# Low-part key operands and the correction matmul in the differential-attention scores

A Trainium2 kernel in Tile, reviewed for correctness before it was run.

## The reference

~~~python
import math
import jax, jax.numpy as jnp
from jax import lax
import numpy as np
D_MODEL = 2048
BATCH = 1
SEQ = 512
DEPTH = 1
CHUNK = 64
Q_BLOCK = 128
EPS = 1e-6
A_WIDTH = D_MODEL // 2
A_HEAD_DIM = 128
A_HEADS = A_WIDTH // A_HEAD_DIM
B_WIDTH = D_MODEL // 2
B_HEADS = 8
B_VDIM = B_WIDTH // B_HEADS
B_QKDIM = B_VDIM // 2
SPLIT_SIZES = [A_WIDTH, A_WIDTH, A_WIDTH, A_WIDTH,
               B_WIDTH, B_WIDTH, B_WIDTH, B_WIDTH,
               D_MODEL, D_MODEL]
N_IN = sum(SPLIT_SIZES)
kernel_name = "hgrn2_diffattn_gated_hybrid"
def rms_norm(x, gain):
    xf = x.astype(jnp.float32)
    y = xf * lax.rsqrt(jnp.mean(xf * xf, axis=-1, keepdims=True) + EPS)
    return (y * gain.astype(jnp.float32)).astype(x.dtype)
def hgrn2_mixer(q, f_logit, inp, lb, out_gain):
    Bsz, T, _ = q.shape
    n = T // CHUNK
    f32 = jnp.float32
    z = f_logit.astype(f32)
    lbf = lb.astype(f32)
    q = jax.nn.silu(q.astype(f32))
    log_f = jnp.log(lbf + (1.0 - lbf) * jax.nn.sigmoid(z))
    k = (1.0 - lbf) * jax.nn.sigmoid(-z)
    v = inp.astype(f32)
    def split(t):
        return t.reshape(Bsz, n, CHUNK, A_HEADS, A_HEAD_DIM).transpose(1, 0, 3, 2, 4)
    causal = jnp.tril(jnp.ones((CHUNK, CHUNK), dtype=bool))
    def step(S, xs):
        qc, kc, vc, lfc = xs
        b = jnp.cumsum(lfc, axis=2)
        diff = b[:, :, :, None, :] - b[:, :, None, :, :]
        decay = jnp.where(causal[None, None, :, :, None],
                          jnp.exp(jnp.minimum(diff, 0.0)), 0.0)
        scores = jnp.einsum('bhtd,bhsd,bhtsd->bhts', qc, kc, decay)
        intra = jnp.einsum('bhts,bhsv->bhtv', scores, vc)
        inter = jnp.einsum('bhtd,bhdv->bhtv', qc * jnp.exp(b), S)
        b_last = b[:, :, -1:, :]
        k_dec = kc * jnp.exp(b_last - b)
        S_new = S * jnp.exp(b_last[:, :, 0, :, None]) + jnp.einsum('bhsd,bhsv->bhdv', k_dec, vc)
        return S_new, intra + inter
    S0 = jnp.zeros((Bsz, A_HEADS, A_HEAD_DIM, A_HEAD_DIM), f32)
    _, out = lax.scan(step, S0, (split(q), split(k), split(v), split(log_f)))
    out = out.transpose(1, 0, 3, 2, 4).reshape(Bsz, T, A_HEADS, A_HEAD_DIM)
    out = rms_norm(out, out_gain)
    return out.reshape(Bsz, T, A_WIDTH)
def diff_attention(q, k, v, q_gain, k_gain, lam_vecs, subln_gain, lambda_init):
    Bsz, T, _ = q.shape
    f32 = jnp.float32
    q = rms_norm(q.reshape(Bsz, T, B_HEADS, 2, B_QKDIM), q_gain).astype(f32)
    k = rms_norm(k.reshape(Bsz, T, B_HEADS, 2, B_QKDIM), k_gain).astype(f32)
    q = q.transpose(0, 2, 1, 3, 4)
    k = k.transpose(0, 2, 1, 3, 4)
    v = v.astype(f32).reshape(Bsz, T, B_HEADS, B_VDIM).transpose(0, 2, 1, 3)
    lv = lam_vecs.astype(f32)
    lam = (jnp.exp(jnp.sum(lv[0] * lv[1])) - jnp.exp(jnp.sum(lv[2] * lv[3])) + lambda_init)
    slopes = jnp.exp2(-8.0 * (jnp.arange(B_HEADS, dtype=f32) + 1.0) / B_HEADS)
    scale = B_QKDIM ** -0.5
    outs = []
    for blk in range(T // Q_BLOCK):
        q0 = blk * Q_BLOCK
        kend = q0 + Q_BLOCK
        qb = q[:, :, q0:kend]
        kb = k[:, :, :kend]
        s = jnp.einsum('bhqcd,bhkcd->bhcqk', qb, kb) * scale
        tq = q0 + jnp.arange(Q_BLOCK)
        tk = jnp.arange(kend)
        dist = jnp.abs(tq[:, None] - tk[None, :]).astype(f32)
        allowed = (tk[None, :] // CHUNK) <= (tq[:, None] // CHUNK)
        s = s - (slopes[:, None, None] * dist)[None, :, None]
        s = jnp.where(allowed[None, None, None], s, -jnp.inf)
        p = jax.nn.softmax(s, axis=-1)
        w = p[:, :, 0] - lam * p[:, :, 1]
        outs.append(jnp.einsum('bhqk,bhkv->bhqv', w, v[:, :, :kend]))
    o = jnp.concatenate(outs, axis=2)
    o = rms_norm(o, subln_gain) * (1.0 - lambda_init)
    return o.transpose(0, 2, 1, 3).reshape(Bsz, T, B_WIDTH)
def setup_inputs(seed: int = 0) -> dict:
    key = jax.random.key(seed)
    ks = jax.random.split(key, 12)
    f32 = jnp.float32
    nrm = lambda k, s, sc: jax.random.normal(k, s, f32) * sc
    return {
        "x": nrm(ks[0], (BATCH, SEQ, D_MODEL), 1.0),
        "norm_w": 1.0 + nrm(ks[1], (DEPTH, D_MODEL), 0.02),
        "w_in": nrm(ks[2], (DEPTH, D_MODEL, N_IN), D_MODEL ** -0.5),
        "a_lower_bound": nrm(ks[3], (DEPTH + 1, A_WIDTH), 0.1),
        "a_out_norm": 1.0 + nrm(ks[4], (DEPTH, A_HEAD_DIM), 0.02),
        "b_q_norm": 1.0 + nrm(ks[5], (DEPTH, B_QKDIM), 0.02),
        "b_k_norm": 1.0 + nrm(ks[6], (DEPTH, B_QKDIM), 0.02),
        "b_lambda": nrm(ks[7], (DEPTH, 4, B_QKDIM), 0.1),
        "b_subln": 1.0 + nrm(ks[8], (DEPTH, B_VDIM), 0.02),
        "w_branch_a": nrm(ks[9], (DEPTH, A_WIDTH, D_MODEL), A_WIDTH ** -0.5),
        "w_branch_b": nrm(ks[10], (DEPTH, B_WIDTH, D_MODEL), B_WIDTH ** -0.5),
        "w_out": nrm(ks[11], (DEPTH, D_MODEL, D_MODEL), D_MODEL ** -0.5),
    }
def reference(x, norm_w, w_in, a_lower_bound, a_out_norm, b_q_norm, b_k_norm,
              b_lambda, b_subln, w_branch_a, w_branch_b, w_out):
    split_idx = [int(v) for v in np.cumsum(SPLIT_SIZES)[:-1]]
    lb_all = jnp.cumsum(jax.nn.softmax(a_lower_bound.astype(jnp.float32), axis=0), axis=0)
    for l in range(DEPTH):
        h = rms_norm(x, norm_w[l])
        proj = jnp.einsum('btd,dn->btn', h, w_in[l])
        (a_q, a_f, a_i, a_g, b_q, b_k, b_v, b_g,
         gate_a, gate_b) = jnp.split(proj, split_idx, axis=-1)
        ya = hgrn2_mixer(a_q, a_f, a_i, lb_all[l], a_out_norm[l]).astype(x.dtype) * jax.nn.silu(a_g)
        lambda_init = 0.8 - 0.6 * math.exp(-0.3 * l)
        yb = diff_attention(b_q, b_k, b_v, b_q_norm[l], b_k_norm[l], b_lambda[l],
                            b_subln[l], lambda_init).astype(x.dtype) * jax.nn.silu(b_g)
        ya = jnp.einsum('btw,wd->btd', ya, w_branch_a[l])
        yb = jnp.einsum('btw,wd->btd', yb, w_branch_b[l])
        mixed = jax.nn.sigmoid(gate_a) * ya + jax.nn.sigmoid(gate_b) * yb
        x = x + jnp.einsum('btd,de->bte', mixed, w_out[l])
    return x
_drawn_inputs = setup_inputs
def setup_inputs(seed=0):
    import zlib
    import numpy as np
    out = dict(_drawn_inputs(seed))
    spreads = {}
    factors = {'norm_w': 4.162,
     'a_lower_bound': 8.0,
     'a_out_norm': 8.0,
     'b_q_norm': 8.0,
     'b_k_norm': 8.0,
     'b_subln': 8.0}
    for name, (base, spread) in spreads.items():
        noise = np.random.default_rng([zlib.crc32(name.encode()), seed]).standard_normal(out[name].shape)
        drawn = base * np.exp(spread * noise) if base else spread * noise
        out[name] = __import__('jax').numpy.asarray(drawn.astype(out[name].dtype))
    for name, factor in factors.items():
        out[name] = (out[name] * factor).astype(out[name].dtype)
    return out
~~~

## The kernel before

This version passed the check below.

~~~python
import math
from collections import deque
from contextlib import ExitStack
import concourse.bass as bass
import concourse.tile as tile
from concourse import mybir
from concourse.masks import make_identity
from concourse._compat import with_exitstack
F32 = mybir.dt.float32
F32R = mybir.dt.float32r
U8 = mybir.dt.uint8
AF = mybir.ActivationFunctionType
ALU = mybir.AluOpType
AX = mybir.AxisListType
P = 128
T = 512
NT = T // P
D = 2048
NK = D // P
WA = 1024
NWA = WA // P
HEADS = 8
QK = 64
EPS = 1e-6
LAM0 = 0.8 - 0.6 * math.exp(0.0)
BIG = 1e30
KC = 2
NSLOT = 49
PRIO = 3000
LEVELS = (2, 8, 32)
C_NW = 0
C_LB = 16
C_AG = 32
C_QG = 33
C_KG = 34
C_SG = 35
C_LAM = 36
N_SMALL = C_LAM + 4 * QK
class Slots:
    def __init__(self, pool, n):
        self.pool, self.free, self.count = pool, deque(range(n)), 0
    def get(self, dt=F32, shape=(P, T)):
        i = self.free.popleft()
        self.count += 1
        t = self.pool.tile(list(shape), dt, name=f"s{i}_{self.count}", tag=f"s{i}")
        return t, i
    def put(self, *slots):
        for _, i in slots:
            self.free.append(i)
@with_exitstack
def hybrid_block(ctx: ExitStack, tc: tile.TileContext, xT, w_in, w_a, w_b, w_out,
                 smalls, cbase, cmask, outT):
    nc = tc.nc
    MUL, ADD, SUB = ALU.mult, ALU.add, ALU.subtract
    const = ctx.enter_context(tc.tile_pool(name="const", bufs=1))
    wpool = ctx.enter_context(tc.tile_pool(name="wpool", bufs=3))
    spool = ctx.enter_context(tc.tile_pool(name="spool", bufs=1))
    small = ctx.enter_context(tc.tile_pool(name="small", bufs=4))
    qmp = ctx.enter_context(tc.tile_pool(name="qmp", bufs=2))
    ps_acc = ctx.enter_context(tc.tile_pool(name="ps_acc", bufs=4, space=bass.MemoryType.PSUM))
    ps_mix = ctx.enter_context(tc.tile_pool(name="ps_mix", bufs=4, space=bass.MemoryType.PSUM))
    slots = Slots(spool, NSLOT)
    def acc_tile():
        return ps_acc.tile([P, T], F32, name="acc", tag="acc")
    def mix_tile():
        return ps_mix.tile([P, T], F32, name="mix", tag="mix")
    sm = const.tile([P, N_SMALL], F32, name="sm")
    nc.scalar.dma_start(out=sm[:, 0:C_LAM], in_=smalls[:, 0:C_LAM])
    ident = const.tile([P, P], F32, name="ident")
    make_identity(nc, ident)
    ones = const.tile([P, P], F32, name="ones")
    nc.vector.memset(ones, 1.0)
    mhalf = const.tile([P, 8], F32, name="mhalf")
    nc.vector.memset(mhalf, -0.5)
    warm = const.tile([P, 1], F32, name="warm")
    nc.scalar.activation(out=warm, in_=ones[:, 0:1], func=AF.Exp)
    masks_s = slots.get(U8, (P, 4, 384))
    masks = masks_s[0]
    def load_masks():
        for i in range(4):
            mi = slots.get(mybir.dt.int32)
            nc.sync.dma_start(out=mi[0][:, 0:384], in_=cmask[:, i, :])
            nc.gpsimd.tensor_copy(out=masks[:, i, :], in_=mi[0][:, 0:384])
            slots.put(mi)
    h_hi = [const.tile([P, T], F32R, name=f"hh{k}") for k in range(NK)]
    h_lo = [const.tile([P, T], F32R, name=f"hl{k}") for k in range(NK)]
    xacc_s = slots.get()
    xacc = xacc_s[0]
    rstd_t = const.tile([P, NT], F32, name="rstd_t")
    rstdB = const.tile([P, T], F32, name="rstdB")
    def load_h(k, xs):
        sq = slots.get()
        x_t = xs[0]
        nw = sm[:, C_NW + k:C_NW + k + 1]
        nc.scalar.activation(out=h_hi[k], in_=x_t, func=AF.Copy, scale=nw)
        nc.vector.scalar_tensor_tensor(out=h_lo[k], in0=x_t, scalar=nw, in1=h_hi[k].bitcast(F32),
                                       op0=MUL, op1=SUB)
        if k == 0:
            nc.scalar.activation(out=xacc, in_=x_t, func=AF.Square)
        else:
            nc.scalar.activation(out=sq[0], in_=x_t, func=AF.Square)
            nc.gpsimd.tensor_tensor(out=xacc, in0=xacc, in1=sq[0], op=ADD)
        slots.put(xs, sq)
    def make_rstd():
        ps = mix_tile()
        for i in range(NT):
            nc.tensor.matmul(ps[:, i:i + 1], lhsT=xacc[:, i * P:(i + 1) * P], rhs=ones[:, 0:1],
                             start=True, stop=True)
        nc.vector.tensor_scalar(out=rstd_t, in0=ps[:, 0:NT], scalar1=1.0 / D, scalar2=EPS, op0=MUL, op1=ADD)
        nc.gpsimd.tensor_tensor(out=rstd_t, in0=rstd_t, in1=mhalf[:, 0:NT], op=ALU.pow)
        ps2 = mix_tile()
        dg = slots.get()
        for i in range(NT):
            nc.vector.tensor_scalar(out=dg[0][:, i * P:(i + 1) * P], in0=ident,
                                    scalar1=rstd_t[:, i:i + 1], scalar2=None, op0=MUL)
            nc.tensor.matmul(ps2[:, i * P:(i + 1) * P], lhsT=ones, rhs=dg[0][:, i * P:(i + 1) * P],
                             start=True, stop=True)
        nc.vector.tensor_copy(out=rstdB, in_=ps2)
        slots.put(dg, xacc_s)
    later = []
    def gemm(wsrc, nk, a_hi, a_lo, stationary_w, evac, before=None, after=None):
        accs = [acc_tile() for _ in range(4)]
        nb = nk // KC
        for kb in range(nb):
            if kb == 1:
                while later:
                    later.pop(0)()
            raw = wpool.tile([P, KC, T], F32, name="raw", tag="raw", bufs=2)
            whi = wpool.tile([P, KC, T], F32R, name="whi", tag="whi")
            wlo = wpool.tile([P, KC, T], F32R, name="wlo", tag="wlo")
            if before is not None:
                before(kb, wsrc(raw, kb))
            else:
                for dst, src in wsrc(raw, kb):
                    nc.sync.dma_start(out=dst, in_=src)
            with tc.high_priority(offset=PRIO):
                step = 1 if before is not None and kb == 0 else KC
                for c in range(0, KC, step):
                    cs = slice(c, c + step)
                    nc.scalar.activation(out=whi[:, cs, :], in_=raw[:, cs, :], func=AF.Copy)
                    nc.vector.tensor_tensor(out=wlo[:, cs, :], in0=raw[:, cs, :], in1=whi[:, cs, :].bitcast(F32),
                                            op=SUB)
            if after is not None and kb == nb - 1:
                with tc.high_priority(offset=PRIO):
                    after()
            for j in range(4):
                for c in range(KC):
                    k = kb * KC + c
                    js = slice(j * P, (j + 1) * P)
                    if stationary_w:
                        prods = ((whi[:, c, js], a_hi[k]), (whi[:, c, js], a_lo[k]), (wlo[:, c, js], a_hi[k]))
                    else:
                        prods = ((a_hi[k][:, js], whi[:, c, :]), (a_hi[k][:, js], wlo[:, c, :]),
                                 (a_lo[k][:, js], whi[:, c, :]))
                    for n, (l, r) in enumerate(prods):
                        nc.tensor.matmul(accs[j], lhsT=l, rhs=r, start=(k == 0 and n == 0),
                                         stop=(k == nk - 1 and n == 2))
                if kb == nb - 1:
                    with tc.high_priority(offset=PRIO):
                        evac(j, accs[j])
    def cols(w, c0):
        def src(raw, kb):
            rows = w[kb * KC * P:(kb + 1) * KC * P, c0:c0 + T].rearrange("(c p) n -> p c n", p=P)
            return [(raw, rows)]
        return src
    def two_cols(w, c0, c1):
        def src(raw, kb):
            r = []
            for i, c in enumerate((c0, c1)):
                rows = w[kb * KC * P:(kb + 1) * KC * P, c:c + T // 2].rearrange("(c p) n -> p c n", p=P)
                r.append((raw[:, :, i * (T // 2):(i + 1) * (T // 2)], rows))
            return r
        return src
    def evac_rows(tiles):
        def evac(j, acc):
            s = slots.get()
            nc.scalar.activation(out=s[0], in_=acc, func=AF.Copy, scale=rstd_t[:, j:j + 1])
            tiles.append(s)
        return evac
    def evac_cols(tiles):
        def evac(j, acc):
            s = slots.get()
            nc.vector.tensor_tensor(out=s[0], in0=acc, in1=rstdB, op=MUL)
            tiles.append(s)
        return evac
    def silu(aps):
        n = aps[0].shape[1]
        sg = [slots.get() for _ in aps]
        for a, g in zip(aps, sg):
            nc.scalar.activation(out=g[0][:, 0:n], in_=a, func=AF.Sigmoid)
        for a, g in zip(aps, sg):
            nc.vector.tensor_tensor(out=a, in0=a, in1=g[0][:, 0:n], op=MUL)
        slots.put(*sg)
    def finish(o, gates, gain, rz, dest):
        sq = slots.get()
        ss = small.tile([P, NT], F32, name="ss", tag="ss")
        rr = small.tile([P, NT], F32, name="rr", tag="rr")
        nc.scalar.activation(out=sq[0], in_=o, func=AF.Square)
        nc.vector.tensor_reduce(out=ss, in_=sq[0].rearrange("p (i v) -> p i v", i=NT), axis=AX.X, op=ADD)
        if rz is None:
            nc.vector.tensor_scalar(out=ss, in0=ss, scalar1=1.0 / P, scalar2=EPS, op0=MUL, op1=ADD)
            nc.gpsimd.tensor_tensor(out=rr, in0=ss, in1=mhalf[:, 0:NT], op=ALU.pow)
        else:
            nc.vector.tensor_tensor(out=ss, in0=ss, in1=rz, op=MUL)
            nc.vector.tensor_tensor(out=ss, in0=ss, in1=rz, op=MUL)
            nc.vector.tensor_scalar(out=ss, in0=ss, scalar1=1.0 / P, scalar2=EPS, op0=MUL, op1=ADD)
            nc.gpsimd.tensor_tensor(out=rr, in0=ss, in1=mhalf[:, 0:NT], op=ALU.pow)
            nc.vector.tensor_tensor(out=rr, in0=rr, in1=rz, op=MUL)
        y = sq[0]
        for i in range(NT):
            nc.vector.scalar_tensor_tensor(out=y[:, i * P:(i + 1) * P], in0=o[:, i * P:(i + 1) * P],
                                           scalar=rr[:, i:i + 1], in1=gates[i],
                                           op0=MUL, op1=MUL)
        def turn():
            yt = mix_tile()
            for i in range(NT):
                nc.tensor.transpose(yt[:, i * P:(i + 1) * P], y[:, i * P:(i + 1) * P], ident)
            slots.put(sq)
            ys = slots.get()
            nc.scalar.activation(out=ys[0], in_=yt, func=AF.Copy, scale=gain)
            dest.append(ys)
        later.append(turn)
    scores_s = [slots.get(F32, (P, NT, P)) for _ in range(2)]
    for s, _ in scores_s:
        nc.gpsimd.memset(s, 0.0)
    def mix_a(head, q, sp, sn, vg, hh, dest):
        sc = scores_s[head % 2][0]
        k = sn[0]
        nc.vector.tensor_scalar(out=k, in0=k, scalar1=omlb[:, head:head + 1], scalar2=None, op0=MUL)
        pf = sp[0]
        nc.scalar.activation(out=pf, in_=pf, func=AF.Ln, scale=omlb[:, head:head + 1], bias=lb[:, head:head + 1])
        nc.vector.tensor_scalar(out=pf, in0=pf, scalar1=0.0, scalar2=None, op0=ALU.min)
        S = slots.get()
        sf = S[0]
        pv = pf.rearrange("p (g m) -> p g m", m=2)
        sv = sf.rearrange("p (g m) -> p g m", m=2)
        qm = qmp.tile([P, 2 * T // 4 * 3], F32, name="qm", tag="qm")
        qv = q[0].rearrange("p (g m) -> p g m", m=2)
        mv = qm.rearrange("p (g m) -> p g m", m=3)
        nc.scalar.activation(out=sv[:, :, 1], in_=pv[:, :, 1], func=AF.Exp)
        nc.gpsimd.tensor_copy(out=mv[:, :, 0:2], in_=qv)
        nc.vector.tensor_tensor(out=mv[:, :, 2], in0=qv[:, :, 1], in1=sv[:, :, 1], op=MUL)
        def scores(level, kt, qm):
            c = (1,) + LEVELS
            c = c[level]
            for half in range(2):
                ps = mix_tile()
                for i in range(2):
                    tt = half * 2 + i
                    nc.tensor.matmul(ps[:, i * 192:(i + 1) * 192], lhsT=kt[:, tt * P:(tt + 1) * P],
                                     rhs=qm[:, tt * 192:(tt + 1) * 192], start=True, stop=True)
                out = sc[:, half * 2:half * 2 + 2, :].rearrange("p i t -> p (i t)")
                mk = masks[:, level, :]
                if level == 0:
                    parts = ((0, 2, 0), (1, 2, 2))
                    w = 3
                    n = 2
                else:
                    parts = ((c, 4 * c, 0), (2 * c, 4 * c, 3 * c), (3 * c, 4 * c, 5 * c))
                    w = 6 * c
                    n = 4 * c
                ov = out.rearrange("p (g m) -> p g m", m=n)
                dv = ps[:, 0:384].rearrange("p (g m) -> p g m", m=w)
                kv = mk.rearrange("p (g m) -> p g m", m=w)
                for a, b, s0 in parts:
                    nc.vector.copy_predicated(out=ov[:, :, a:b], mask=kv[:, :, s0:s0 + b - a],
                                              data=dv[:, :, s0:s0 + b - a])
        scores(0, k, qm)
        nc.gpsimd.memset(sv[:, :, 1], 0.0)
        nc.gpsimd.tensor_copy(out=sv[:, :, 0], in_=pv[:, :, 1])
        nc.vector.tensor_tensor(out=pv[:, :, 1], in0=pv[:, :, 1], in1=pv[:, :, 0], op=ADD)
        def double(c):
            p4 = pf.rearrange("p (g m c) -> p g m c", m=2, c=c)
            s4 = sf.rearrange("p (g m c) -> p g m c", m=2, c=c)
            n = T // (2 * c)
            nc.vector.tensor_tensor(out=s4[:, :, 0, :], in0=s4[:, :, 0, :],
                                    in1=p4[:, :, 1, c - 1:c].broadcast_to([P, n, c]), op=ADD)
            nc.vector.tensor_tensor(out=p4[:, :, 1, :], in0=p4[:, :, 1, :],
                                    in1=p4[:, :, 0, c - 1:c].broadcast_to([P, n, c]), op=ADD)
        for level, c in enumerate(LEVELS):
            G = T // (4 * c)
            kt, et = slots.get(), slots.get()
            qm = qmp.tile([P, 2 * T // 4 * 3], F32, name="qm", tag="qm")
            nc.scalar.activation(out=kt[0], in_=sf, func=AF.Exp)
            p4 = pf.rearrange("p (g m) -> p g m", m=4 * c)
            e = et[0][:, 0:384].rearrange("p (g m) -> p g m", m=3 * c)
            nc.scalar.activation(out=e, in_=p4[:, :, c:4 * c], func=AF.Exp)
            nc.vector.tensor_tensor(out=kt[0], in0=kt[0], in1=k, op=MUL)
            q4 = q[0].rearrange("p (g m) -> p g m", m=4 * c)
            m6 = qm.rearrange("p (g m) -> p g m", m=6 * c)
            nc.vector.tensor_tensor(out=m6[:, :, 0:3 * c], in0=q4[:, :, c:4 * c], in1=e, op=MUL)
            m6b = qm.rearrange("p (g m c) -> p g m c", m=6, c=c)
            e4 = et[0][:, 0:384].rearrange("p (g m c) -> p g m c", m=3, c=c)
            nc.vector.tensor_tensor(out=m6b[:, :, 3:5, :], in0=m6b[:, :, 1:3, :],
                                    in1=e4[:, :, 0:2, c - 1:c].broadcast_to([P, G, 2, c]), op=MUL)
            nc.vector.tensor_tensor(out=m6b[:, :, 5, :], in0=m6b[:, :, 4, :],
                                    in1=e4[:, :, 0, c - 1:c].broadcast_to([P, G, c]), op=MUL)
            scores(level + 1, kt[0], qm)
            slots.put(kt, et)
            double(c)
            double(2 * c)
        kd, qe = slots.get(), slots.get()
        nc.scalar.activation(out=kd[0], in_=sf, func=AF.Exp)
        nc.scalar.activation(out=qe[0], in_=pf, func=AF.Exp)
        dec = small.tile([P, NT], F32, name="dec", tag="dec")
        nc.vector.tensor_copy(out=dec, in_=qe[0].rearrange("p (i t) -> p i t", i=NT)[:, :, P - 1])
        nc.vector.tensor_tensor(out=kd[0], in0=kd[0], in1=k, op=MUL)
        nc.vector.tensor_tensor(out=qe[0], in0=qe[0], in1=q[0], op=MUL)
        psk = mix_tile()
        for i in range(NT - 1):
            nc.tensor.transpose(psk[:, i * P:(i + 1) * P], kd[0][:, i * P:(i + 1) * P], ident)
        kdT = slots.get()
        n3 = (NT - 1) * P
        nc.scalar.copy(out=kdT[0][:, 0:n3], in_=psk[:, 0:n3])
        psu = mix_tile()
        for i in range(NT - 1):
            nc.tensor.matmul(psu[:, i * P:(i + 1) * P], lhsT=kdT[0][:, i * P:(i + 1) * P],
                             rhs=vg[i][0][:, hh * P:(hh + 1) * P], start=True, stop=True)
        st = slots.get()
        nc.vector.tensor_copy(out=st[0][:, 0:P], in_=psu[:, 0:P])
        for i in range(1, NT - 1):
            nc.vector.scalar_tensor_tensor(out=st[0][:, i * P:(i + 1) * P], in0=st[0][:, (i - 1) * P:i * P],
                                           scalar=dec[:, i:i + 1], in1=psu[:, i * P:(i + 1) * P],
                                           op0=MUL, op1=ADD)
        o = mix_tile()
        for i in range(NT):
            oi = o[:, i * P:(i + 1) * P]
            nc.tensor.matmul(oi, lhsT=sc[:, i, :], rhs=vg[i][0][:, hh * P:(hh + 1) * P],
                             start=True, stop=(i == 0))
            if i > 0:
                nc.tensor.matmul(oi, lhsT=qe[0][:, i * P:(i + 1) * P], rhs=st[0][:, (i - 1) * P:i * P],
                                 start=False, stop=True)
        slots.put(S, kd, qe, kdT, st, q, sp, sn)
        finish(o, [v[0][:, 256 + hh * P:256 + (hh + 1) * P] for v in vg], ga, None, dest)
    def proj_a(p, first):
        c = p * 256
        qz, vg = [], []
        before = after = None
        if first:
            xs = [slots.get() for _ in range(NK)]
            def load_x(k):
                nc.sync.dma_start(out=xs[k][0], in_=xT[k * P:(k + 1) * P, :])
            def before(kb, wsrc):
                for k in range(3 * kb - 1, min(3 * kb + 2, NK)) if kb else ():
                    load_x(k)
                for c in range(KC):
                    k = kb * KC + c
                    if kb == 0:
                        load_x(c)
                    for dst, src in wsrc:
                        nc.sync.dma_start(out=dst[:, c], in_=src[:, c])
                    load_h(k, xs[k])
            after = make_rstd
        gemm(two_cols(w_in, c, WA + c), NK, h_hi, h_lo, True, evac_cols(qz), before, after)
        if first:
            load_masks()
        gemm(two_cols(w_in, 2 * WA + c, 3 * WA + c), NK, h_hi, h_lo, False, evac_rows(vg))
        silu([t[0] for t in qz[0:2]])
        sp = [slots.get(), slots.get()]
        for i in range(2):
            nc.scalar.activation(out=sp[i][0], in_=qz[2 + i][0], func=AF.Sigmoid)
            nc.scalar.activation(out=qz[2 + i][0], in_=qz[2 + i][0], func=AF.Sigmoid, scale=-1.0)
        silu([t[0][:, 256:512] for t in vg])
        return qz[0:2], sp, qz[2:4], vg
    def proj_b(head):
        tiles = []
        def src(raw, kb):
            rows = w_in[kb * KC * P:(kb + 1) * KC * P, 4 * WA:8 * WA].rearrange("(c p) (s n) -> p c s n", p=P, s=4)
            return [(raw[:, c, :].rearrange("p (s n) -> p s n", s=4), rows[:, c, :, head * P:(head + 1) * P])
                    for c in range(KC)]
        gemm(src, NK, h_hi, h_lo, False, evac_rows(tiles))
        for s in tiles:
            sq = slots.get()
            ss = small.tile([P, 4], F32, name="qs", tag="qs")
            rr = small.tile([P, 4], F32, name="qr", tag="qr")
            nc.scalar.activation(out=sq[0][:, 0:256], in_=s[0][:, 0:256], func=AF.Square)
            nc.vector.tensor_reduce(out=ss, in_=sq[0][:, 0:256].rearrange("p (g d) -> p g d", d=QK), axis=AX.X, op=ADD)
            nc.vector.tensor_scalar(out=ss, in0=ss, scalar1=1.0 / QK, scalar2=EPS, op0=MUL, op1=ADD)
            nc.gpsimd.tensor_tensor(out=rr, in0=ss, in1=mhalf[:, 0:4], op=ALU.pow)
            sv = s[0][:, 0:256].rearrange("p (g d) -> p g d", d=QK)
            nc.vector.tensor_tensor(out=sv, in0=sv, in1=rr.rearrange("p (g o) -> p g o", o=1).broadcast_to([P, 4, QK]),
                                    op=MUL)
            slots.put(sq)
        silu([s[0][:, 384:512] for s in tiles])
        return tiles
    def mix_b(head, tiles, bias, dest):
        halves = (slice(0, QK), slice(QK, P))
        st, lows = [], []
        for part, gain in ((0, gq), (1, gk)):
            ps = mix_tile()
            for i in range(NT):
                nc.tensor.transpose(ps[:, i * P:(i + 1) * P], tiles[i][0][:, part * P:(part + 1) * P], ident)
            two = [slots.get(F32R), slots.get(F32R)]
            lo = slots.get(F32R)
            for c in range(2):
                cs, other = halves[c], halves[1 - c]
                hi = two[c][0]
                nc.scalar.activation(out=hi[cs, :], in_=ps[cs, :], func=AF.Copy, scale=gain[cs, :])
                nc.vector.scalar_tensor_tensor(out=lo[0][cs, :], in0=ps[cs, :], scalar=gain[cs, :],
                                               in1=hi[cs, :].bitcast(F32), op0=MUL, op1=SUB)
                nc.scalar.dma_start(out=hi[other, :].bitcast(F32),
                                    in_=(lo[0] if part == 0 else hi)[cs, :].bitcast(F32))
            st.append(two)
            lows.append(lo)
        slots.put(lows[0])
        q2, k2, klo = st[0], st[1], lows[1][0]
        nc.gpsimd.tensor_scalar(out=bias, in0=base, scalar1=2.0 ** -(head + 1), scalar2=None, op0=MUL)
        mn = small.tile([P, 2 * NT], F32, name="mn", tag="mn")
        z = small.tile([P, 2 * NT], F32, name="z", tag="z")
        rz = small.tile([P, NT], F32, name="rz", tag="rz")
        probs, wTs = [None] * NT, [None] * NT
        def scores(i):
            n = (i + 1) * P
            nm = max(n, 2 * P)
            pr = [slots.get(), slots.get()]
            probs[i] = pr
            f = small.tile([P, 2], F32, name="f", tag="f")
            ps = None
            for c in range(2):
                cs = halves[c]
                if c == 0 or nm > 2 * P:
                    ps = mix_tile()
                pc = ps[:, 2 * P:4 * P] if c == 1 and nm == 2 * P else ps[:, 0:nm]
                ts = slice(i * P, (i + 1) * P)
                nc.tensor.matmul(pc, lhsT=q2[c][0][:, ts], rhs=k2[c][0][:, 0:nm], start=True, stop=False)
                nc.tensor.matmul(pc, lhsT=q2[c][0][cs, ts], rhs=klo[cs, 0:nm], start=False, stop=True)
                e = 2 * i + c
                nc.vector.tensor_tensor_reduce(out=pr[c][0][:, 0:n], in0=pc[:, 0:n], in1=bias[:, T - n:T],
                                               scale=1.0, scalar=3.0e38, op0=ADD, op1=ALU.min,
                                               accum_out=mn[:, e:e + 1])
                nc.scalar.activation(out=pr[c][0][:, 0:n], in_=pr[c][0][:, 0:n], func=AF.Exp, scale=-1.0,
                                     bias=mn[:, e:e + 1], accum_out=z[:, e:e + 1])
            nc.vector.reciprocal(out=f[:, 0:1], in_=z[:, 2 * i + 1:2 * i + 2])
            nc.vector.reciprocal(out=rz[:, i:i + 1], in_=z[:, 2 * i:2 * i + 1])
            nc.vector.tensor_tensor(out=f[:, 1:2], in0=f[:, 0:1], in1=z[:, 2 * i:2 * i + 1], op=MUL)
            nc.vector.tensor_tensor(out=f[:, 1:2], in0=f[:, 1:2], in1=nlam, op=MUL)
            w = pr[0][0]
            nc.vector.scalar_tensor_tensor(out=w[:, 0:n], in0=pr[1][0][:, 0:n], scalar=f[:, 1:2], in1=w[:, 0:n],
                                           op0=MUL, op1=ADD)
        def transposes(i):
            n = (i + 1) * P
            w = probs[i][0][0]
            pt = mix_tile()
            for j in range(i + 1):
                nc.tensor.transpose(pt[:, j * P:(j + 1) * P], w[:, j * P:(j + 1) * P], ident)
            wTs[i] = slots.get()
            nc.scalar.copy(out=wTs[i][0][:, 0:n], in_=pt[:, 0:n])
            slots.put(*probs[i])
        def values(i, o):
            for j in range(i + 1):
                nc.tensor.matmul(o[:, i * P:(i + 1) * P], lhsT=wTs[i][0][:, j * P:(j + 1) * P],
                                 rhs=tiles[j][0][:, 256:384], start=(j == 0), stop=(j == i))
            slots.put(wTs[i])
        scores(0)
        scores(1)
        scores(2)
        transposes(0)
        transposes(1)
        scores(3)
        transposes(2)
        o = mix_tile()
        for i in range(NT):
            if i == 2:
                transposes(3)
            values(i, o)
        slots.put(*q2, *k2, lows[1])
        finish(o, [t[0][:, 384:512] for t in tiles], gb, rz, dest)
    def merge(gate0, w, ys, emit):
        gates = {}
        def gate(g):
            gates[g] = []
            gemm(cols(w_in, gate0 + g * T), NK, h_hi, h_lo, True, evac_cols(gates[g]))
            for s in gates[g]:
                nc.scalar.activation(out=s[0], in_=s[0], func=AF.Sigmoid)
        gate(0)
        gate(1)
        ys = [split(t) for t in ys]
        for g in range(4):
            gemm(cols(w, g * T), NWA, [h[0] for h, _ in ys], [l[0] for _, l in ys], True,
                 lambda j, acc: emit(j, acc, gates[g][j]))
            if g + 2 < 4:
                gate(g + 2)
        for h, l in ys:
            slots.put(h, l)
    def split(t):
        hi, lo = slots.get(F32R), slots.get(F32R)
        nc.scalar.activation(out=hi[0], in_=t[0], func=AF.Copy)
        nc.vector.tensor_tensor(out=lo[0], in0=t[0], in1=hi[0].bitcast(F32), op=SUB)
        slots.put(t)
        return hi, lo
    def mixers_a(p, st, ya):
        q, sp, sn, vg = st
        for hh in range(2):
            mix_a(2 * p + hh, q[hh], sp[hh], sn[hh], vg, hh, ya)
        slots.put(*vg)
    def head_b(head, tiles, yb):
        mix_b(head, tiles, bias, yb)
        slots.put(*tiles)
    ya, yb, ma, mixed = [], [], [], []
    st = proj_a(0, True)
    nc.sync.dma_start(out=sm[:, C_LAM:N_SMALL], in_=smalls[:, C_LAM:N_SMALL])
    lb = const.tile([P, HEADS], F32, name="lb")
    omlb = const.tile([P, HEADS], F32, name="omlb")
    alb = sm[:, C_LB:C_LB + 16]
    mx = const.tile([P, HEADS], F32, name="mx")
    ee = const.tile([P, 2 * HEADS], F32, name="ee")
    nc.vector.tensor_tensor(out=mx, in0=alb[:, 0:8], in1=alb[:, 8:16], op=ALU.max)
    nc.vector.tensor_tensor(out=ee[:, 0:8], in0=alb[:, 0:8], in1=mx, op=SUB)
    nc.vector.tensor_tensor(out=ee[:, 8:16], in0=alb[:, 8:16], in1=mx, op=SUB)
    nc.scalar.activation(out=ee, in_=ee, func=AF.Exp)
    nc.vector.tensor_tensor(out=mx, in0=ee[:, 0:8], in1=ee[:, 8:16], op=ADD)
    nc.vector.reciprocal(out=mx, in_=mx)
    nc.vector.tensor_tensor(out=lb, in0=ee[:, 0:8], in1=mx, op=MUL)
    nc.vector.tensor_scalar(out=omlb, in0=lb, scalar1=-1.0, scalar2=1.0, op0=MUL, op1=ADD)
    nlam = const.tile([P, 1], F32, name="nlam")
    lv = const.tile([P, 2, QK], F32, name="lv")
    ls = const.tile([P, 2], F32, name="ls")
    lam4 = sm[:, C_LAM:C_LAM + 4 * QK].rearrange("p (a b d) -> p a b d", a=2, b=2)
    nc.vector.tensor_tensor(out=lv, in0=lam4[:, :, 0, :], in1=lam4[:, :, 1, :], op=MUL)
    nc.vector.tensor_reduce(out=ls, in_=lv, axis=AX.X, op=ADD)
    nc.scalar.activation(out=ls, in_=ls, func=AF.Exp)
    nc.vector.tensor_tensor(out=nlam, in0=ls[:, 1:2], in1=ls[:, 0:1], op=SUB)
    nc.vector.tensor_scalar(out=nlam, in0=nlam, scalar1=-LAM0, scalar2=None, op0=ADD)
    gq = const.tile([P, 1], F32, name="gq")
    nc.vector.tensor_scalar(out=gq, in0=sm[:, C_QG:C_QG + 1], scalar1=-(QK ** -0.5), scalar2=None, op0=MUL)
    gk = sm[:, C_KG:C_KG + 1]
    gb = const.tile([P, 1], F32, name="gb")
    nc.vector.tensor_scalar(out=gb, in0=sm[:, C_SG:C_SG + 1], scalar1=1.0 - LAM0, scalar2=None, op0=MUL)
    ga = sm[:, C_AG:C_AG + 1]
    mixers_a(0, st, ya)
    for p in range(1, 4):
        mixers_a(p, proj_a(p, False), ya)
    slots.put(masks_s, *scores_s)
    t0 = proj_b(0)
    base = qmp.tile([P, T], F32, name="base", tag="qm")
    bias = qmp.tile([P, T], F32, name="bias", tag="qm")
    nc.gpsimd.dma_start(out=base, in_=cbase)
    head_b(0, t0, yb)
    head_b(1, proj_b(1), yb)
    def emit_a(j, acc, gate):
        nc.vector.tensor_tensor(out=gate[0], in0=acc, in1=gate[0], op=MUL)
        ma.append(gate)
    merge(8 * WA, w_a, ya, emit_a)
    for head in range(2, HEADS):
        head_b(head, proj_b(head), yb)
    def emit_b(j, acc, gate):
        m = ma[len(mixed)]
        nc.vector.tensor_tensor(out=gate[0], in0=acc, in1=gate[0], op=MUL)
        nc.vector.tensor_tensor(out=gate[0], in0=m[0], in1=gate[0], op=ADD)
        slots.put(m)
        mixed.append(split(gate))
    merge(8 * WA + D, w_b, yb, emit_b)
    for g in range(4):
        def evac_out(j, acc, g=g):
            e = g * 4 + j
            s, r = slots.get(), slots.get()
            nc.scalar.dma_start(out=r[0], in_=xT[e * P:(e + 1) * P, :])
            parts = 2 if e == NK - 1 else 1
            for i in range(parts):
                ts = slice(i * T // parts, (i + 1) * T // parts)
                nc.vector.tensor_tensor(out=s[0][:, ts], in0=acc[:, ts], in1=r[0][:, ts], op=ADD)
                nc.sync.dma_start(out=outT[e * P:(e + 1) * P, ts], in_=s[0][:, ts])
            slots.put(s, r)
        gemm(cols(w_out, g * T), NK, [h[0] for h, _ in mixed], [l[0] for _, l in mixed], True, evac_out)
def _consts():
    import numpy as np
    p = np.arange(P)[:, None]
    rel = np.arange(T)[None, :] - (T - P)
    base = np.abs(p - rel).astype(np.float32)
    base[(rel // QK) > (p // QK)] = BIG
    masks = np.zeros((P, 4, 384), np.int32)
    s = np.arange(P)
    for i in range(2):
        for g in range(P // 2):
            c0 = i * 192 + g * 3
            masks[:, 0, c0] = s == 2 * g
            masks[:, 0, c0 + 1] = s == 2 * g + 1
            masks[:, 0, c0 + 2] = s == 2 * g
        for lv, c in enumerate(LEVELS):
            for g in range(P // (4 * c)):
                x = i * 192 + g * 6 * c
                for delta in (1, 2, 3):
                    for m in range(delta, 4):
                        masks[:, lv + 1, x:x + c] = ((s // c) == 4 * g + m - delta)[:, None]
                        x += c
    return base, masks
def kernel(**inputs):
    import numpy as _np
    import concourse.bacc as _bacc
    import concourse.tile as _tile
    from concourse import mybir as _mybir
    from concourse.bass_utils import run_bass_kernel_spmd as _run
    a = {k: _np.asarray(v) for k, v in inputs.items()}
    def column(v):
        return _np.ascontiguousarray(v.reshape(-1, P).T)
    smalls = _np.concatenate([
        column(a["norm_w"][0]),
        column(a["a_lower_bound"][0]), column(a["a_lower_bound"][1]),
        column(a["a_out_norm"][0]),
        column(_np.concatenate([a["b_q_norm"][0]] * 2)),
        column(_np.concatenate([a["b_k_norm"][0]] * 2)),
        column(a["b_subln"][0]),
        _np.repeat(a["b_lambda"].reshape(1, 4 * QK), P, axis=0),
    ], axis=1)
    base, masks = _consts()
    ins = {
        "xT": a["x"][0].T, "w_in": a["w_in"][0], "w_a": a["w_branch_a"][0], "w_b": a["w_branch_b"][0],
        "w_out": a["w_out"][0], "smalls": smalls, "cbase": base, "cmask": masks,
    }
    nc = _bacc.Bacc("TRN2", target_bir_lowering=False, num_devices=1)
    arrays, args = {}, []
    for name, v in ins.items():
        v = _np.ascontiguousarray(v)
        arrays[f"in_{name}_dram"] = v
        args.append(nc.dram_tensor(f"in_{name}_dram", v.shape, _mybir.dt.from_np(v.dtype), kind="ExternalInput").ap())
    args.append(nc.dram_tensor("out_0_dram", (D, T), F32, kind="ExternalOutput").ap())
    with _tile.TileContext(nc, schedule_with_timeline_sim=True) as tc:
        hybrid_block(tc, *args)
    r = _run(nc, [arrays], core_ids=[0])
    return _np.ascontiguousarray(r.results[0]["out_0_dram"].T)[None]
~~~

## The change

The attention scores are built from float32r products of split operands: a query tile stacks its high and low parts over 128 partitions, and a key tile repeats its high part in both halves. The change gives each of the two components its own low-part tile and, for the keys, copies that low part into the other 64 partitions by DMA. The correction matmul then contracts all 128 partitions instead of a 64-row half. It adds the low-by-low term to the score and leaves every matmul in the score stage with the same full-array shape.

~~~diff
--- before.py
+++ after.py
@@ -390,21 +390,24 @@
             ps = mix_tile()
             for i in range(NT):
                 nc.tensor.transpose(ps[:, i * P:(i + 1) * P], tiles[i][0][:, part * P:(part + 1) * P], ident)
             two = [slots.get(F32R), slots.get(F32R)]
-            lo = slots.get(F32R)
+            lo = [slots.get(F32R), slots.get(F32R)]
             for c in range(2):
                 cs, other = halves[c], halves[1 - c]
-                hi = two[c][0]
+                hi, l = two[c][0], lo[c][0]
                 nc.scalar.activation(out=hi[cs, :], in_=ps[cs, :], func=AF.Copy, scale=gain[cs, :])
-                nc.vector.scalar_tensor_tensor(out=lo[0][cs, :], in0=ps[cs, :], scalar=gain[cs, :],
+                nc.vector.scalar_tensor_tensor(out=l[cs, :], in0=ps[cs, :], scalar=gain[cs, :],
                                                in1=hi[cs, :].bitcast(F32), op0=MUL, op1=SUB)
-                nc.scalar.dma_start(out=hi[other, :].bitcast(F32),
-                                    in_=(lo[0] if part == 0 else hi)[cs, :].bitcast(F32))
+                if part == 0:
+                    nc.scalar.dma_start(out=hi[other, :].bitcast(F32), in_=l[cs, :].bitcast(F32))
+                else:
+                    nc.scalar.dma_start(out=hi[other, :].bitcast(F32), in_=hi[cs, :].bitcast(F32))
+                    nc.scalar.dma_start(out=l[other, :].bitcast(F32), in_=l[cs, :].bitcast(F32))
             st.append(two)
             lows.append(lo)
-        slots.put(lows[0])
-        q2, k2, klo = st[0], st[1], lows[1][0]
+        slots.put(*lows[0])
+        q2, k2, kl2 = st[0], st[1], lows[1]
         nc.gpsimd.tensor_scalar(out=bias, in0=base, scalar1=2.0 ** -(head + 1), scalar2=None, op0=MUL)
         mn = small.tile([P, 2 * NT], F32, name="mn", tag="mn")
         z = small.tile([P, 2 * NT], F32, name="z", tag="z")
         rz = small.tile([P, NT], F32, name="rz", tag="rz")
@@ -416,15 +419,14 @@
             probs[i] = pr
             f = small.tile([P, 2], F32, name="f", tag="f")
             ps = None
             for c in range(2):
-                cs = halves[c]
                 if c == 0 or nm > 2 * P:
                     ps = mix_tile()
                 pc = ps[:, 2 * P:4 * P] if c == 1 and nm == 2 * P else ps[:, 0:nm]
                 ts = slice(i * P, (i + 1) * P)
                 nc.tensor.matmul(pc, lhsT=q2[c][0][:, ts], rhs=k2[c][0][:, 0:nm], start=True, stop=False)
-                nc.tensor.matmul(pc, lhsT=q2[c][0][cs, ts], rhs=klo[cs, 0:nm], start=False, stop=True)
+                nc.tensor.matmul(pc, lhsT=q2[c][0][:, ts], rhs=kl2[c][0][:, 0:nm], start=False, stop=True)
                 e = 2 * i + c
                 nc.vector.tensor_tensor_reduce(out=pr[c][0][:, 0:n], in0=pc[:, 0:n], in1=bias[:, T - n:T],
                                                scale=1.0, scalar=3.0e38, op0=ADD, op1=ALU.min,
                                                accum_out=mn[:, e:e + 1])
@@ -462,9 +464,9 @@
         for i in range(NT):
             if i == 2:
                 transposes(3)
             values(i, o)
-        slots.put(*q2, *k2, lows[1])
+        slots.put(*q2, *k2, *kl2)
         finish(o, [t[0][:, 384:512] for t in tiles], gb, rz, dest)
     def merge(gate0, w, ys, emit):
         gates = {}
         def gate(g):
~~~

## The check

The check is the build for the chip, then a run in the instruction-level simulator with its race detector on. The run must end, and the outputs must be finite and agree with the reference within bounds. The ways it can end:

A. it passes
B. a data race: two accesses to the same memory (SBUF, PSUM or DRAM) that nothing orders, a PSUM bank conflict among them
C. a semaphore race: a wait that different increments can meet, or an increment or clear that is not ordered with a wait and can change what the wait sees
D. deadlock or hang: instructions wait on each other for ever, whether the build finds the cycle, the simulator stops, or the run times out
E. NaN or inf turns up in an output or on the way
F. wrong values: finite, but they differ from the reference by more than the check allows
G. a read of memory that was never written or still holds another tile's data, or an access out of bounds
H. the build refuses the kernel: no space, an operand or instruction that the hardware rules do not allow, or a check of the builder such as low-precision accumulation
I. the chip stops the program with an error

## The review, before the run

**Slots, the scarcest resource.** Each part of `mix_b` now takes two low tiles instead of one, so the prologue takes 8 slots. `slots.put(*lows[0])` brings this down to 6, where it was 5.
- The worst head is 7. It starts with `ma` 16, `yb` 7 (flushed in `proj_b(7)`) and `tiles` 4, which is 27 slots.
- The prologue raises this to 35, and the put lowers it to 33.
- `scores(0..2)` adds 6, giving 39. `transposes(0)` takes its `wTs` slot before it frees `probs`, giving 40.
- `transposes(0)` and `transposes(1)` end at 37, `scores(3)` gives 39, and `transposes(2)` touches 40 again. `NSLOT` is 49.
- The tightest point of the kernel is the second `merge`: 16 split `ys`, plus gates, `ma` and `mixed`, reaches 48, and 49 inside `split`. No `mix_b` slot is held there, because `slots.put(*q2, *k2, *kl2)` returns all six. `popleft` never meets an empty deque.

The FIFO rotation of slot numbers shifts. Every `put` still follows the last emitted use, so a reused tag waits only on earlier work. SBUF size is unchanged.

**Initialised bytes.**
- Query side: `hi[cs]` comes from ScalarE and `hi[other]` from the DMA of `l[cs]`. The other half of the query's `l` is never written, but nothing reads it.
- Key side: `l[cs]` comes from VectorE and `l[other]` from the new DMA, so all 128 partitions of `kl2[c]` are filled before the full-height read.

**Layout.** For c=0, `q2` is [qhi; qlo], `k2` is [khi; khi] and `kl2` is [klo; klo]. For c=1 the query halves swap and the key tiles stay symmetric. The two matmuls give (qhi+qlo)·khi and (qhi+qlo)·klo. No term is counted twice, and the new qlo·klo term is tiny and moves towards the exact product.

**Ordering.** The DMA reads one half of a tile and writes the disjoint half. The key's `hi` tile already did this in the passing version. Tile tracks VectorE write → DMA read → DMA write → matmul read, and slot release waits for the DMAs too. The extra ScalarE-queue DMAs carry generated semaphores; the kernel writes no manual counts.

**PSUM, the place that deserves the least trust.** For i=0 and i=1 both components share one bank: `pc = ps[:, 2 * P:4 * P] if c == 1 and nm == 2 * P`.
- The second matmul of c=0 now waits for a DMA that may land after the operands of c=1's `start=True` matmul are ready.
- If the scheduler hoisted that start, it would clear the bank's written bits. The c=0 correction would then overwrite its partial sum (the Trainium skill's PSUM page describes this).
- Same-bank accesses within one PSUM tile are serialised in code order, so the c=1 start follows c=0's second matmul and its `tensor_tensor_reduce`.
- The unchanged `o` accumulation in `mix_a` depends on the same protection. `sc` for later i can be ready before `st`, yet that version passed.
- The number and lifetime order of `mix` tiles do not change.

**Operand rules.**
- The float32r tiles are bitcast to F32 on both sides of the DMA, so there is no cast on a hardware queue.
- A float32r matmul over DMA-filled halves was already accepted for `q2` and `k2`.
- The `scalar_tensor_tensor` operands all start at partition 0 or all at 64.
- Output width is at most 512 columns, one bank.

**Names.** `klo` is gone everywhere, `cs` is unused in `scores`, and `lows[0]` and `kl2` are lists of (tile, index) pairs, as `put(*...)` expects.

**Numerics.** The bias, the minimum, the exponent and the normalisation are untouched, and score error can only shrink.

Chances: A 94%, B 1%, C 0.5%, D 1%, E 0.5%, F 1.5%, G 0.5%, H 1%, I 0%.
Forecast: A.

## The result

The version passed the check. It also gave the right result on a Trainium2 chip.

## Which parts matter

Each of these was run through the same check:

- the change without its part at lines 420 to 420 (from `cs = halves[c]`) of the kernel before: passed the check

## Why

**Written bytes of the widened operand.** The correction matmul now reads `rhs=kl2[c][0][:, 0:nm]` on all 128 partitions. For the keys, VectorE writes rows `cs` of `l`, and `nc.scalar.dma_start(out=l[other, :].bitcast(F32), in_=l[cs, :].bitcast(F32))` fills the other 64.
- The DMA's source and destination rows are disjoint. Tile dependencies order VectorE write, DMA and matmul, with no hand-written semaphore.
- Leaving out that second DMA would make the matmul read 64 rows that were never written for this tile (not run).
- On the query side the other half of `l` stays unwritten, but the only reader is the DMA of `l[cs, :]`.

**Row pairing.** For component 0, `q2` holds qhi in rows 0–63 and qlo in rows 64–127. For component 1 the halves are exchanged. `k2` and `kl2` hold the same 64 rows twice, so either query order works.
- The first matmul gives (qhi+qlo)·khi and the second gives (qhi+qlo)·klo, so each of the four products occurs once.
- Had the key DMA filled `l[other]` from `hi`, qlo·khi would have been added twice and qlo·klo lost (not run).
- The old single low tile, read at full height, would have paired qlo of one component with klo of the other. That error is only second order, so a check with bounds might not have shown it (not run).

**Slots.** `mix_b` takes eight slots in its prologue, and `slots.put(*lows[0])` leaves six.
- In head 7 the start is 16 `ma` + 7 `yb` + 4 `tiles` = 27.
- The prologue peaks at 35 and falls to 33. `scores(0)` to `scores(2)` bring 39, and the first `transposes` touches 40, against `NSLOT = 49`.
- `slots.put(*q2, *k2, *kl2)` returns all six.

That return matters because the second `merge` has no spare slot. It stands at 40 after `ys` is split, 44 after `gate(2)` and 48 after `gate(3)`, and `split` inside `emit_b` reaches 49. One key low tile left out of the `put` would leak a slot in each of eight heads. `gate(2)` would then need 52, and `popleft` would fail on an empty deque while the kernel is traced (not run).

**The shared bank.** For i=0 and i=1, `nm` is 256 and both components use one `mix` tile through `pc = ps[:, 2 * P:4 * P] if c == 1 and nm == 2 * P`. Component 1's `start=True` matmul must not run between component 0's two matmuls. If it did, it would clear the written bits of the whole bank in the same quadrants, and the second matmul would overwrite the first; the Trainium skill's PSUM page states this and adds that the chip raises no error. The new wait on the low-part DMA could give a scheduler a reason to hoist that start, though the start also waits for its own DMA-filled operands. Same-bank accesses of one PSUM tile keep code order, so it stays behind. The sharing itself is unchanged from the earlier passing version.

**Numerics and operands.** The added qlo·klo term is small and belongs to the exact product. Both sides of each DMA are bitcast to F32, so no cast is asked of the ScalarE queue. The output is at most 512 columns.

**What the evidence does not settle.** The only partial run leaves `cs = halves[c]` in place. That name is no longer read in `scores`, so this run says nothing about the DMA, the slots or the bank. No run removes any of those protections, and no timing is shown, so whether the change gains speed is open.

## On a chip

The Trainium skill's DMA page says completion is not first-in first-out per issuing engine, so the four key DMAs of `mix_b` may land in another order on a chip. The result states that the chip also gave the right values, which supports the ordering. Nothing shown says how many chip runs or timings that covers.

## The review in hindsight

The forecast was right. The deciding steps were the row-by-row layout of `q2`, `k2` and `kl2`, and the finding that the VectorE write of `l[cs]` and the new DMA of `l[other]` together fill every partition the full-height matmul reads. The slot count also holds when recounted: 40 at the worst point of head 7, and 49 of 49 inside `split` in the second `merge`, which makes the return of all six slots essential.

The shared PSUM bank was rightly named as the place deserving least trust. It was closed by the rule that same-bank accesses of one tile keep code order, and by comparison with the `o` accumulation in `mix_a`. No line of the kernel forces that order explicitly, and the runs confirm it only by passing.

One sentence overreaches: "score error can only shrink". The added term belongs to the exact product, but the low parts are float32r tiles and the sum is still rounded, so an individual score need not improve. The point did not affect the outcome.

## What to carry to other kernels

When a matmul is widened from part of the partitions to all of them, list who writes every row of both operands, and write out which row meets which, so that no product is missing or counted twice. When a helper takes more slots from a shared pool, count the peak inside the helper and also the tightest later point, since a leaked slot may show only there. When a matmul between a start and a stop gains a new wait, check which other accumulation group shares its bank and what keeps that group's start behind it; as noted above, on the chip such a mistake gives wrong numbers and no error.
